# A change to a kernel

A Trainium2 kernel in raw Bass. Each change is traced through the code before it is run; then its result is given, and at the end why.

## The inputs

From the reference program:

~~~python
D_MODEL = 1024
BATCH = 1
SEQ = 512
DEPTH = 2
N_EVEN = (DEPTH + 1) // 2
N_ODD = DEPTH // 2
NORM_EPS = 1e-6
D_FF = 4 * D_MODEL
LRU_WIDTH = D_MODEL // 2
LRU_BLOCKS = 8
LRU_BLOCK = LRU_WIDTH // LRU_BLOCKS
CONV_WIDTH = 4
LRU_C = 8.0
RWKV_WIDTH = D_MODEL // 2
RWKV_HEAD = 64
RWKV_HEADS = RWKV_WIDTH // RWKV_HEAD
DECAY_LORA = 64
AAA_LORA = 64
GATE_LORA = 128
RWKV_LN_EPS = 64e-5
RWKV_COLS = 3 * RWKV_WIDTH + DECAY_LORA + AAA_LORA + GATE_LORA
AB_IN = 2 * LRU_WIDTH + RWKV_COLS
RET_HEADS = 4
RET_QK = D_MODEL
RET_V = 2 * D_MODEL
RET_DK = RET_QK // RET_HEADS
RET_DV = RET_V // RET_HEADS
RET_CHUNK = 128
RET_EPS = 1e-6
ROPE_BASE = 10000.0
RET_IN = 2 * RET_QK + 2 * RET_V
kernel_name = "hybrid_rglru_rwkv7_retention_trunk"
~~~

The reference program's inputs, by name, type and shape:

~~~text
x: float32 [1, 512, 1024]
norm_mix_pre: float32 [2, 1024]
norm_mix_post: float32 [2, 1024]
norm_ffn_pre: float32 [2, 1024]
norm_ffn_post: float32 [2, 1024]
ffn_w_in: float32 [2, 1024, 4096]
ffn_w_out: float32 [2, 4096, 1024]
ab_w_in: float32 [1, 1024, 2816]
ab_w_out: float32 [1, 1024, 1024]
lru_conv_w: float32 [1, 4, 512]
lru_conv_b: float32 [1, 512]
lru_wa: float32 [1, 8, 64, 64]
lru_ba: float32 [1, 512]
lru_wx: float32 [1, 8, 64, 64]
lru_bx: float32 [1, 512]
lru_lambda: float32 [1, 512]
rwkv_mu: float32 [1, 1792]
rwkv_w0: float32 [1, 512]
rwkv_w2: float32 [1, 64, 512]
rwkv_a0: float32 [1, 512]
rwkv_a2: float32 [1, 64, 512]
rwkv_g2: float32 [1, 128, 512]
rwkv_k_k: float32 [1, 512]
rwkv_k_a: float32 [1, 512]
rwkv_r_k: float32 [1, 512]
rwkv_ln_w: float32 [1, 512]
rwkv_ln_b: float32 [1, 512]
ret_w_in: float32 [1, 1024, 6144]
ret_w_out: float32 [1, 2048, 1024]
~~~

## The kernel

This version passes the check below. Parts that the changes do not touch are left out, as marked.

~~~python
from contextlib import ExitStack
import numpy as np
import concourse.bass as bass
from concourse import mybir
F32 = mybir.dt.float32
F32R = mybir.dt.float32r
ALU = mybir.AluOpType
ACT = mybir.ActivationFunctionType
P = 128
D = 1024
T = 512
KT = D // P
# ... lines 13 to 15 left out
C = 64
NCH = T // C
# ... lines 18 to 73 left out
SERIES_OF = {name: (group, k, len(names.split())) for group, names in SERIES.items()
             for k, name in enumerate(names.split())}
def constants():
    c = np.zeros((P, NCONST), np.float32)
    row, col = np.arange(P)[:, None] % C, np.arange(C)[None, :]
# ... lines 79 to 83 left out
    for at, r, k in ((K_D16T, col, row), (K_D16, row, col)):
# ... lines 85 to 107 left out
def trunk_kernel(nc, x, weights, pairs, vectors, const, ret_const, last_gain, out):
    with ExitStack() as ctx:
        def sb(name, cols, dt=F32):
            return ctx.enter_context(nc.sbuf_tensor(name, [P] + (cols if isinstance(cols, list) else [cols]), dt))
        sems = {}
        def S(name):
            name = SERIES_OF.get(name, (name,))[0]
            if name not in sems:
                sems[name] = ctx.enter_context(nc.semaphore(name))
            return sems[name]
# ... lines 118 to 147 left out
        class Place:
            def __init__(self, at=start):
                self.at = at
            def __call__(self, name, cols, dt=F32):
                cols = cols if isinstance(cols, list) else [cols]
                t = nc.alloc_sbuf_tensor_at(name, [P] + cols, dt, offset=self.at)
                self.at += (int(np.prod(cols)) * 4 + 31) // 32 * 32
# ... lines 155 to 157 left out
        sq, sums, hn = norm("sq", [KT, T]), norm("sums", [2, T]), norm("hn", [2, T])
# ... lines 159 to 161 left out
        W = [ab(f"W{i}", T) if i not in (4, 5, 10) else None for i in range(12)]
        unit_squared, z_r, z_x = ab("unit_squared", [2, T]), ab("z_r", [2, T]), ab("z_x", [2, T])
        W[4], W[10] = unit_squared[:, 0, :], unit_squared[:, 1, :]
        W[5], Rd = z_r[:, 0, :], z_r[:, 1, :]
        Zt, X2 = z_x[:, 0, :], z_x[:, 1, :]
        yH, yL = ([ab(f"{n}{i}", [2, T], F32R) for i in range(2)] for n in ("yH", "yL"))
        Bt, Kt, Vt, ARB, ARK, O = (ab(n, T) for n in ("Bt", "Kt", "Vt", "ARB", "ARK", "O"))
        bonus, gout, mixdiff = (ab(n, T) for n in ("bonus", "gout", "mixdiff"))
        lora, gate_in, lax, Uag = (ab(n, T) for n in ("lora", "gate_in", "lax", "Uag"))
# ... lines 171 to 199 left out
        SC_AT, NSC = [0, 512, 896, 1152], 1280
# ... lines 201 to 206 left out
        bank = [twin[i // 2][:, i % 2 * T:(i % 2 + 1) * T] for i in range(8)]
# ... lines 208 to 217 left out
        def table(k):
            return cst[:, k:k + C][:, None, :].to_broadcast([P, NCH, C])
# ... lines 220 to 255 left out
        def columns(c, j, rows=KT, width=2 * P):
            return [wtile(c, k, j * P, width) for k in range(rows)]
        def units(pe, use, banks, ws, xs, left=0, tile_ready=None, part=None):
            for b in banks if part is None or part[0] == 0 else ():
# ... lines 260 to 262 left out
            for k, (xh, xl) in enumerate(xs):
                if part is not None and not part[0] <= k < part[1]:
# ... lines 265 to 267 left out
                for b, w in zip(banks, ws):
# ... lines 269 to 271 left out
                    if first and left > 0:
                        mm.then_inc(S("chunk_left"), 1)
                    mm = pe.matmul(bank[b][:], wh, xl, start=False, stop=False)
                    if first and left > 1:
# ... lines 276 to 279 left out
        def token_sums(pe, b, src, first, last):
            for t in range(TT):
                mm = pe.matmul(bank[b][:, t:t + 1], src[:, t * P:(t + 1) * P], ones1, start=(first and t == 0),
                               stop=(last and t == TT - 1), skip_group_check=True)
# ... lines 284 to 418 left out
        def out_by_token_pe(pe, use, c, done):
            for n, banks in enumerate(TOKEN_BANKS):
# ... lines 421 to 424 left out
                for half in range(2):
                    cj = c + 4 + 2 * n + half
                    chunk_ready(pe, cj)
                    for t, b in enumerate(banks):
# ... lines 429 to 441 left out
        def out_by_token_act(act, use, c, q):
            for n, banks in enumerate(TOKEN_BANKS):
                split_hi(act, c + 6 + 2 * n)
                for t, b in enumerate(banks):
# ... lines 446 to 458 left out
        def out_by_token_dve(dve, use, c, q):
# ... lines 460 to 467 left out
            for n, banks in enumerate(TOKEN_BANKS):
                split_lo(dve, c + 6 + 2 * n)
                for t, b in enumerate(banks):
# ... lines 471 to 497 left out
        def ffn_pe(pe, use, c0, m, layer):
            for q in range(QUARTERS):
                done = 8 * QUARTERS * layer + 8 * q
                c = c0 + 8 * q
                def a_tile(kt):
                    pe.wait_ge(S("a_lo"), done + kt + 1)
                for j in range(0, 8 if layer else 16, 2):
# ... lines 505 to 518 left out
                    for k in range(2):
                        left = 0 if k else 2 if q == 0 and j == 4 else 1
                        units(pe, use, [(j + k) % 4], [columns(cj, k)], X if j < 8 else A, left,
# ... lines 522 to 536 left out
        def ffn_act(act, use, c0, m, layer):
            for q in range(QUARTERS):
                done = 8 * QUARTERS * layer + 8 * q
                for j in range(8 if layer else 16):
# ... lines 541 to 548 left out
                    if j % 2 == 0 and (q or j):
                        split_hi(act, c0 + 8 * q + j // 2 + 2)
                    if layer and q == 1 and j < 4:
                        turn_h_act(act, j)
                if layer:
                    out_by_token_act(act, use, c0 + 8 * q, q)
            if not layer:
                post_root_act(act, m)
        def ffn_dve(dve, use, c0, m, layer):
            dve.wait_ge(S("rb_ready"), m + 1)
            for q in range(QUARTERS):
                done = 8 * QUARTERS * layer + 8 * q
                for j in range(8 if layer else 16):
# ... lines 562 to 569 left out
                        dve.wait_ge(S(f"acc_free{b}"), u)
                        nc.vector.tensor_tensor(squared[:, j % 2, :], relu[:, j % 2, :], relu[:, j % 2, :],
                                                ALU.mult).then_inc(S("a_square"), 1)
                        dve.wait_ge(S("a_square"), done + j + 1)
                        dve.wait_ge(S("a_hi"), done + j + 1)
                        nc.vector.tensor_tensor(AL[:, j, :], squared[:, j % 2, :], AH[:, j, :],
                                                ALU.subtract).then_inc(S("a_lo"), 1)
                    else:
                        add_to_f(dve, use, b, j - 8, q == 0)
                        if q == QUARTERS - 1 and j in (12, 14):
                            post_sum_dve(dve, m, j // 2 - 6)
                    if j % 2 == 0 and (q or j):
                        split_lo(dve, c0 + 8 * q + j // 2 + 2)
                if layer:
                    out_by_token_dve(dve, use, c0 + 8 * q, q)
        UNITS = {"k": (0, 1), "r": (0, 0), "v": (1, 0), "ax": (1, 1), "ag": (2, 0)}
        ROWS = (slice(0, C), slice(C, P))
        def in_bank(name, pair):
            if pair == 0 and name in ("k", "r"):
                return 2 if name == "k" else 7
            return 1 if name in ("r", "v") else 0
        def in_unit(pe, use, name, pair, part=(0, KT)):
            k, half = UNITS[name]
            c = in_chunk(pair) + k
            new = name in ("k", "ax", "ag")
            if new and part[0] == 0 and c != 1:
                chunk_ready(pe, c)
            units(pe, use, [in_bank(name, pair)], [columns(c, half, KT, P if name == "ag" else 2 * P)], X,
                  1 if new and part[0] == 0 and (name != "k" or pair == 0) else 0, part=part)
        def in_evac(dve, use, name, pair):
            b = in_bank(name, pair)
            n = use.next(b)
            dve.wait_ge(S(f"acc_full{b}"), n)
            if pair:
                dve.wait_ge(*nth({"r": "r_mixed", "k": "k_mixed", "v": "v_mixed", "ax": "lru_in",
                                  "ag": "ya_ready"}[name], pair))
            dst = {"r": Ur[:, 1:], "k": Uk[:, 1:], "v": Uv[:, 1:], "ax": Uax[:, 3:], "ag": Uag[:]}[name]
            nc.vector.tensor_tensor(dst, bank[b][:], rB[:], ALU.mult).then_inc(S(f"acc_free{b}"), 1)
            dve.wait_ge(S(f"acc_free{b}"), n)
        CH = [(i, par, j) for i in range(NCH // 2) for par in range(2) for j in range(2)]
        def square(half, i):
            at = half * (T // 2) + i * C
            return slice(at, at + C)
        def vectors_to_t(pe, pr, lhsT, rhs, signal, left=0):
            for n, (i, par, j) in enumerate(CH):
                rows, cols = ROWS[j], slice((2 * i + par) * C, (2 * i + par + 1) * C)
                mm = pe.matmul(bank[2 * pr + j][ROWS[par], i * C:(i + 1) * C], lhsT[rows, cols], rhs[rows, cols],
                               start=True, stop=True)
                if left and n == 0:
                    mm.then_inc(S("chunk_left"), 1)
            mm.then_inc(S(signal), 1)
        def two_sums(pr, j, par, i):
            return bank[2 * pr + j][ROWS[par], :].rearrange("p (w x) -> p w x", w=2)[:, :, i * C:(i + 1) * C]
        def two_vectors_to_t(pe, pr, lhsT, rhs, signal):
            for i, par, j in CH:
                rows, cols = ROWS[j], slice((2 * i + par) * C, (2 * i + par + 1) * C)
                mm = pe.matmul(two_sums(pr, j, par, i), lhsT[rows, cols], rhs[rows, :, cols], start=True, stop=True)
            mm.then_inc(S(signal), 1)
        def two_turned(pe, pr, lhsT, rhs, signal):
            for i, par, j in CH:
                rows, cols = ROWS[j], square(par, i)
                mm = pe.matmul(two_sums(pr, j, par, i), lhsT[rows, cols], rhs[rows, :, cols], start=True, stop=True)
            mm.then_inc(S(signal), 1)
        def by_token(pe, b, vector, signal):
            for i in range(NCH // 2):
                mm = pe.transpose(bank[b][:, i * P:(i + 1) * P], vector[:, i * P:(i + 1) * P], eye)
            mm.then_inc(S(signal), 1)
        def vectors_to_n(pe, b, lhsT, rhs, signal):
            for i, par, j in CH:
                rows, cols = ROWS[j], slice((2 * i + par) * C, (2 * i + par + 1) * C)
                mm = pe.matmul(bank[b][rows, square(par, i)], lhsT[rows, cols], rhs[rows, cols], start=True, stop=True)
            mm.then_inc(S(signal), 1)
        def turned(pe, pr, lhsT, rhs, signal):
            for i, par, j in CH:
                rows, cols = ROWS[j], square(par, i)
                mm = pe.matmul(bank[2 * pr + j][ROWS[par], i * C:(i + 1) * C], lhsT[rows, cols], rhs[rows, cols],
                               start=True, stop=True)
            mm.then_inc(S(signal), 1)
        def kept(pe, b, lhsT, rhs, signal):
            for i, par, j in CH:
# ... lines 650 to 655 stand in the diff
            return t[:].rearrange("p (b x) -> p b x", b=2)
        def blocks_of_twin(pr, w=0):
            return twin[pr][:].rearrange("p (b x t) -> p b x t", b=2, t=C)[:, :, w * NCH // 2:(w + 1) * NCH // 2, :]
        def blocks(t):
            return t[:].rearrange("p (b i t) -> p b i t", b=2, t=C)
        def by_parity(t):
            return t[:].rearrange("p (i b t) -> p b i t", b=2, t=C)
        def table4(k):
            return cst[:, k:k + C][:, None, None, :].to_broadcast([P, 2, NCH // 2, C])
        def head_sums(pe, b, src, signal):
            for t in range(TT):
                mm = pe.matmul(bank[b][:, 2 * t:2 * t + 2], src[:, t * P:(t + 1) * P], head1,
                               start=(t == 0), stop=(t == TT - 1), skip_group_check=True)
            mm.then_inc(S(signal), 1)
        def head_spread(pe, b, src, signal):
            for t in range(TT):
                for j, rows in enumerate(ROWS):
                    mm = pe.matmul(bank[b][rows, t * P:(t + 1) * P],
                                   src[:, 2 * t + j:2 * t + j + 1].to_broadcast([P, C]), eye,
                                   start=True, stop=True)
            mm.then_inc(S(signal), 1)
        LAST = PAIRS - 1
        def out_bank(m, pair):
            return (2, 5, 6, 7, 1, 0, 4, 3)[m] if pair == LAST else (1, 0, 3, 4)[m % 4] if pair == LAST - 1 else (m + 1) % 2
        def y_tile(pe, pair):
            def ready(k):
                pe.wait_ge(S("yb_lo" if k else "ya_lo"), pair + 1)
            return ready
        def out_units(pe, use, pair, ms=range(KT)):
            c = out_chunk(pair)
            if 0 in ms:
                chunk_ready(pe, c)
            y = pair % 2
            ws = [[wtile(c, k, m * P, D) for k in range(2)] for m in range(KT)]
            ys = [(yH[y][:, k, :], yL[y][:, k, :]) for k in range(2)]
            if pair == LAST:
                units(pe, use, [out_bank(m, pair) for m in range(4)], ws[:4], ys, 1, y_tile(pe, pair))
            for m in ms:
                if pair < LAST or m >= 4:
                    units(pe, use, [out_bank(m, pair)], [ws[m]], ys, 1 if m == 0 and pair < LAST - 1 else 0,
                          y_tile(pe, pair) if m == 0 else None)
        def front_pe(pe, use, p):
            def need(*names):
                for name in names:
                    pe.wait_ge(*nth(name, p + 1))
            def was(*names):
                for name in names:
                    pe.wait_ge(*nth(name, p))
            def low_ranks():
                w = pp[p % 2]
                pe.wait_ge(S(f"pp_loaded{p % 2}"), 16 * (p // 2) + 16)
                pe.matmul(bank[3][:], w[0:C, P_W2A2:P_W2A2 + P], lora[0:C, :], start=True, stop=True).then_inc(S("lin_w"), 1)
                pe.matmul(bank[4][:], w[C:P, P_W2A2:P_W2A2 + P], lora[C:P, :], start=True, stop=True).then_inc(S("lin_a"), 1)
            if p == PAIRS:
                out_units(pe, use, LAST - 1, (0,))
                was("ys")
                pe.matmul(bank[5][:], heads, Zt[:], start=True, stop=True).then_inc(S("y_sum"), 1)
                out_units(pe, use, LAST - 1, (1, 2))
                was("yc_sq")
                head_sums(pe, 6, ARK, "y_var")
                out_units(pe, use, LAST - 1, (3, 4))
                was("ln_inv")
                head_spread(pe, 7, lninv, "ln_spread")
                out_units(pe, use, LAST - 1, (5, 6, 7))
                was("yn")
                out_units(pe, use, LAST)
                return
            if p == 0:
                pe.wait_ge(S("half_lo"), 2)
                in_unit(pe, use, "k", 0, (0, 4))
                chunk_ready(pe, 1)
                in_unit(pe, use, "k", 0, (4, KT))
                pe.wait_ge(S("lora_ready"), 1)
                low_ranks()
            else:
                low_ranks()
                was("ys")
                pe.matmul(bank[5][:], heads, Zt[:], start=True, stop=True).then_inc(S("y_sum"), 1)
                in_unit(pe, use, "k", p, (0, 3))
                was("yc_sq")
                head_sums(pe, 6, ARK, "y_var")
                in_unit(pe, use, "k", p, (3, KT))
                was("ln_inv")
                head_spread(pe, 7, lninv, "ln_spread")
            in_unit(pe, use, "r", p, (0, 4))
            need("kk_sq")
            head_sums(pe, 6, W[7], "kk_sum")
            in_unit(pe, use, "r", p, (4, KT))
            need("kk_inv")
            if p:
                was("yc")
            head_spread(pe, 5, kkinv, "kk_spread")
            in_unit(pe, use, "ax", p)
            need("rk_ready")
            if p:
                was("yn")
            pe.matmul(bank[7][:], heads, W[3][:], start=True, stop=True).then_inc(S("rk_sum"), 1)
            pe.wait_ge(S("lora_ready"), 2)
            pe.matmul(bank[2][:], pp[p % 2][:, P_G2:P_G2 + P], gate_in[:], start=True, stop=True).then_inc(S("lin_g"), 1)
            in_unit(pe, use, "v", p)
            need("lru_in", "decay_rate", "iclr")
            pe.wait_ge(S("gate_blocks"), 4 * p + 4)
            pe.matmul(bank[3][:], BDa[:], lax[:], start=True, stop=True).then_inc(S("gate_r"), 1)
            pe.matmul(bank[4][:], BDx[:], lax[:], start=True, stop=True).then_inc(S("gate_i"), 1)
            in_unit(pe, use, "ag", p)
            if 0 < p < LAST:
                out_units(pe, use, p - 1)
        def chunks_pe(pe, use, p):
            def need(*names):
                for name in names:
                    pe.wait_ge(*nth(name, p + 1))
            need("z_ready", "b_ready", "kk_spread", "bonus")
            vectors_to_t(pe, 3, W[5], W[6], "azb", 1)
            need("lru_i", "rd_ready")
            two_vectors_to_t(pe, 2, W[6], z_r, "azb_t")
            pe.wait_ge(S("acc_free1"), use.now(1))
            vectors_to_n(pe, 1, W[6], W[5], "azb_n")
            need("nn", "nt", "g_out", "lru_r")
            turned(pe, 1, W[0], W[1], "m2")
            need("o")
            turned(pe, 3, W[1], W[0], "m2_t")
            need("nt_n")
            by_token(pe, 1, W[5], "z_turned")
            need("m2_s", "m2_ts")
            turned(pe, 1, W[10], W[9], "m4")
            need("e1")
            two_turned(pe, 3, W[9], unit_squared, "e2")
            need("arb")
            two_vectors_to_t(pe, 2, W[7], z_r, "azk_t")
            need("m4_s", "m4_ts", "m4_i")
            turned(pe, 1, W[0], W[11], "m8")
            need("e2_s")
            turned(pe, 3, W[1], W[10], "e4")
            need("z_by_token")
            by_token(pe, 1, W[2], "v_turned")
            need("m8_i", "e4_s")
            turned(pe, 1, W[9], W[5], "e8")
            need("azk", "v_by_token")
            kept(pe, 1, W[8], Vt, "x2")
            need("dt_s")
            turned(pe, 3, W[2], O, "po")
            turned(pe, 1, O, W[2], "po_t")
            need("x2_s", "ark")
            two_turned(pe, 2, W[2], z_x, "yz")
            by_token(pe, 1, W[7], "k_turned")
            need("po_s", "po_ts")
            kept(pe, 6, W[0], W[1], "po2")
            need("yz_s", "ipt")
            kept(pe, 7, W[4], W[10], "t1z")
            need("yx_s")
            kept(pe, 2, W[4], W[11], "t1x")
            need("k_by_token")
            by_token(pe, 1, W[6], "b_turned")
            need("t1z_s", "ip2")
            turned(pe, 2, W[8], W[0], "w1")
            need("t1x_s")
            turned(pe, 3, W[8], W[1], "w2")
            need("w1_s", "b_by_token")
# ... lines 814 to 856 stand in the diff
                for name in names:
                    act.wait_ge(*nth(name, p + 1))
            def was(*names):
                for name in names:
                    act.wait_ge(*nth(name, p))
            def evac(name, dst, b, ready, func=ACT.Copy, **kw):
                need(name)
                nc.scalar.activation(dst[:], bank[b][:], func, **kw).then_inc(S(ready), 1)
            if p:
                was("y_heads")
                nc.scalar.activation(by_parity(Zt), blocks_of_twin(3), ACT.Copy).then_inc(S("ys"), 1)
            if p < PAIRS:
                act.wait_ge(S(f"pp_loaded{p % 2}"), 16 * (p // 2) + 16)
                evac("lin_w", W[3], 3, "decay_rate", ACT.Sigmoid, bias=pv(Q_W0, p))
                evac("lin_a", W[4], 4, "iclr", ACT.Sigmoid, bias=pv(Q_A0, p))
            if p:
                was("yc")
                nc.scalar.activation(ARK[:], Vt[:], ACT.Square).then_inc(S("yc_sq"), 1)
                was("y_var")
                nc.scalar.activation(lnroot[:], bank[6][:, 0:8], ACT.Sqrt, bias=epsc[:, 1:2],
                                     scale=1.0 / C).then_inc(S("ln_root"), 1)
            if p < PAIRS:
                if p == 0:
                    need("k_mixed")
                    nc.scalar.activation(W[7][:], W[1][:], ACT.Square, scale=pv(Q_KK, p)).then_inc(S("kk_sq"), 1)
                need("cumlog")
                nc.scalar.activation(W[9][:], W[5][:], ACT.Exp, scale=EXP_HALF).then_inc(S("dec_inv"), 1)
                nc.scalar.activation(W[8][:], W[5][:], ACT.Exp, scale=-EXP_HALF).then_inc(S("dec"), 1)
                need("cumlog_before")
                nc.scalar.activation(W[10][:], W[6][:], ACT.Exp, scale=-EXP_HALF).then_inc(S("dec_before"), 1)
                if p:
                    need("k_mixed")
                    nc.scalar.activation(W[7][:], W[1][:], ACT.Square, scale=pv(Q_KK, p)).then_inc(S("kk_sq"), 1)
                need("kk_floor")
                nc.scalar.activation(kkroot[:], kkm[:], ACT.Sqrt).then_inc(S("kk_root"), 1)
                if p:
                    split_hi(act, 4 * p + 2)
            if p:
                was("yb_ready")
                nc.scalar.activation(yH[(p - 1) % 2][:, 1, :], Zt[:], ACT.Copy).then_inc(S("yb_hi"), 1)
            if p < PAIRS:
                split_hi(act, 4 * p + 3)
                if p:
                    was("yb_ready")
                evac("lin_g", gout, 2, "g_out")
                evac("gate_r", ARB, 3, "lru_r", ACT.Sigmoid, bias=pv(Q_BA, p))
                evac("gate_i", Bt, 4, "lru_i", ACT.Sigmoid, bias=pv(Q_BX, p))
                need("lru_r")
                nc.scalar.activation(Kt[:], ARB[:], ACT.Tanh, scale=sp[:, 10, p:p + 1]).then_inc(S("lru_tanh"), 1)
                need("lru_tanh")
                nc.scalar.activation(ARB[:], ARB[:], ACT.Exp, scale=sp[:, 11, p:p + 1]).then_inc(S("lru_a"), 1)
                nc.scalar.activation(Kt[:], Kt[:], ACT.Sqrt).then_inc(S("lru_root"), 1)
                need("lru_scale")
                nc.scalar.activation(Uag[:], Uag[:], ACT.Gelu_apprx_tanh).then_inc(S("gelu"), 1)
                if p in FILLED:
                    ya_high(act, p)
                    split_hi(act, 4 * p + 4)
        FILLED = range(1, LAST)
        def ya_high(act, p):
            act.wait_ge(*nth("ya_ready", p + 1))
            nc.scalar.activation(yH[p % 2][:, 0, :], Bt[:], ACT.Copy).then_inc(S("ya_hi"), 1)
        def chunks_act(act, use, p):
            def need(*names):
                for name in names:
                    act.wait_ge(*nth(name, p + 1))
            def evac(name, dst, pr, ready):
                need(name)
                nc.scalar.activation(halves(dst), of_twin(pr), ACT.Copy).then_inc(S(ready), 1)
            def evac_bank(name, dst, b, ready):
                need(name)
                nc.scalar.activation(dst[:], bank[b], ACT.Copy).then_inc(S(ready), 1)
            def evac_tokens(name, dst, b, ready):
                need(name)
                nc.scalar.activation(blocks(dst), by_parity(bank[b]), ACT.Copy).then_inc(S(ready), 1)
            evac("m2", W[9], 1, "m2_s")
            evac_tokens("z_turned", Zt, 1, "z_by_token")
            evac("m4", W[11], 1, "m4_s")
            need("e2")
            nc.scalar.activation(halves(W[0]), of_twin(3, 1), ACT.Copy).then_inc(S("m4_ts"), 1)
            need("azk_t")
            evac("e4", W[5], 3, "e4_s")
            evac_tokens("v_turned", Vt, 1, "v_by_token")
# ... lines 939 to 946 left out
            evac_tokens("k_turned", Kt, 1, "k_by_token")
            evac_bank("t1z", W[0], 7, "t1z_s")
            evac_tokens("b_turned", Bt, 1, "b_by_token")
# ... lines 950 to 961 left out
        def front_dve(dve, use, p):
# ... lines 963 to 968 left out
            def conv():
                nc.vector.tensor_scalar(lax[:], Uax[:, 0:T], pv(Q_CW, p), pv(Q_CB, p), ALU.mult, ALU.add).then_inc(S("conv"), 1)
                for k in range(1, 4):
                    dve.wait_ge(S("conv"), 3 * p + k)
                    nc.vector.scalar_tensor_tensor(lax[:], Uax[:, k:k + T], pv(Q_CW + k, p), lax[:], ALU.mult,
                                                   ALU.add).then_inc(S("lru_in" if k == 3 else "conv"), 1)
            def normalized():
                was("ln_spread", "yc")
                nc.vector.tensor_tensor(O[:], Vt[:], bank[7][:], ALU.mult).then_inc(S("yn"), 1)
# ... lines 978 to 988 left out
            def head_centred():
                was("ys", "y_sum")
                nc.vector.scalar_tensor_tensor(Vt[:], bank[5][:], -1.0 / C, Zt[:], ALU.mult,
# ... lines 992 to 1060 left out
            for dst, k in ((BDa, P_WA), (BDx, P_WX)):
                for j, rows in enumerate(ROWS):
                    nc.vector.tensor_copy(dst[rows, j * C:(j + 1) * C],
                                          pp[p % 2][rows, k:k + C]).then_inc(S("gate_blocks"), 1)
# ... lines 1065 to 1067 left out
            in_evac(dve, use, "v", p)
            need("b_ready")
            shift_mix(dve, p, "v")
            need("rk_sum", "v_mixed")
            nc.vector.tensor_tensor(bonus[:], W[2][:], bank[7][:], ALU.mult).then_inc(S("bonus"), 1)
            need("lru_i", "lru_in")
            nc.vector.tensor_tensor(Bt[:], Bt[:], lax[:], ALU.mult).then_inc(S("lru_iu"), 1)
            in_evac(dve, use, "ag", p)
            need("lru_a", "lru_root")
            nc.vector.scalar_tensor_tensor(Kt[:], ARB[:], 1.0, Kt[:], ALU.add, ALU.mult).then_inc(S("lru_scale"), 1)
            if p in FILLED:
                adds(0)
                lru_drive(dve, p)
                adds(1)
                lru_scan(dve, p)
                adds(2)
                ya_out(dve, p)
                adds(3)
                ya_low(dve, p)
                adds(4, 5, 6, 7)
        def lru_drive(dve, p):
            dve.wait_ge(*nth("lru_scale", p + 1))
            dve.wait_ge(*nth("lru_iu", p + 1))
            nc.vector.tensor_tensor(Kt[:], Kt[:], Bt[:], ALU.mult).then_inc(S("lru_drive"), 1)
        def lru_scan(dve, p):
            dve.wait_ge(*nth("lru_drive", p + 1))
            nc.vector.tensor_tensor_scan(Bt[:], ARB[:], Kt[:], 0.0, ALU.mult, ALU.add).then_inc(S("lru_h"), 1)
        def ya_out(dve, p):
            dve.wait_ge(*nth("lru_h", p + 1))
            dve.wait_ge(*nth("gelu", p + 1))
            nc.vector.tensor_tensor(Bt[:], Bt[:], Uag[:], ALU.mult).then_inc(S("ya_ready"), 1)
        def ya_low(dve, p):
            dve.wait_ge(*nth("ya_hi", p + 1))
            nc.vector.tensor_tensor(yL[p % 2][:, 0, :], Bt[:], yH[p % 2][:, 0, :], ALU.subtract).then_inc(S("ya_lo"), 1)
        def chunks_dve(dve, use, p):
            def need(*names):
                for name in names:
                    dve.wait_ge(*nth(name, p + 1))
            def masked(dst, pr, k, name, ready, w=0):
                need(name)
                nc.vector.tensor_tensor(blocks(dst), blocks_of_twin(pr, w), table4(k), ALU.mult).then_inc(S(ready), 1)
            def unit_added(dst, pr, name, ready):
                need(name)
                nc.vector.tensor_tensor(blocks(dst), blocks_of_twin(pr), table4(K_EYE2), ALU.add).then_inc(S(ready), 1)
            def copied(dst, pr, name, ready):
                need(name)
                nc.vector.tensor_copy(halves(dst), of_twin(pr)).then_inc(S(ready), 1)
            masked(W[1], 3, K_D16, "azb", "nn")
            masked(W[0], 2, K_D16T, "azb_t", "nt")
            masked(O, 3, K_O, "azb", "o")
            need("azb_n")
            nc.vector.tensor_tensor(chunked(W[4]), chunked(bank[1]), table(K_D16T), ALU.mult).then_inc(S("nt_n"), 1)
            copied(W[10], 3, "m2_t", "m2_ts")
            need("lru_iu")
            masked(lax, 2, K_LE, "azb_t", "arb", 1)
            need("m4_s")
            unit_added(W[1], 1, "m4", "m4_i")
            need("m4_ts", "nt_i", "e2")
            nc.vector.tensor_tensor(blocks(W[10]), blocks_of_twin(3), blocks(W[3]), ALU.add).then_inc(S("e2_s"), 1)
            masked(W[8], 2, K_LT, "azk_t", "azk")
            unit_added(W[9], 1, "m8", "m8_i")
            masked(ARK, 2, K_LE, "azk_t", "ark", 1)
            if p in FILLED:
                split_lo(dve, 4 * p + 4)
            else:
                lru_drive(dve, p)
                lru_scan(dve, p)
                ya_out(dve, p)
            copied(W[1], 1, "po_t", "po_ts")
            unit_added(W[4], 1, "po_t", "ipt")
            if p not in FILLED:
                ya_low(dve, p)
            need("po2")
            nc.vector.tensor_tensor(chunked(W[8]), chunked(bank[6]), table(K_EYE2), ALU.add).then_inc(S("ip2"), 1)
            need("t1x")
            nc.vector.tensor_copy(W[1][:], bank[2][:]).then_inc(S("t1x_s"), 1)
            copied(W[9], 3, "w2", "w2_s")
            unit_added(W[11], 1, "gg", "g_s")
            need("qq", "rd_ready")
            nc.vector.tensor_tensor(blocks(W[10]), by_parity(Rd), blocks_of_twin(2), ALU.add).then_inc(S("q_s"), 1)
# ... lines 1148 to 1154 stand in the diff
            if p:
                split_lo(dve, 4 * p + 5)
        def chunks_pool(pool, p):
            pool.wait_ge(*nth("nt", p + 1))
            nc.gpsimd.tensor_tensor(chunked(W[3]), chunked(W[0]), table(K_EYE2), ALU.add).then_inc(S("nt_i"), 1)
            pool.wait_ge(*nth("nt_n", p + 1))
            nc.gpsimd.tensor_tensor(chunked(W[4]), chunked(W[4]), table(K_EYE2), ALU.add).then_inc(S("e1"), 1)
        def front_pool(pool, p):
            if p and p + 1 < PAIRS:
                pool.wait_ge(*nth("y_affine", p))
                pool.dma_start(pp[(p + 1) % 2][:], pairs[p + 1]).then_inc(S(f"pp_loaded{(p + 1) % 2}"), 16)
        def mixers_ab(eng, use, front, chunks):
            for p in range(PAIRS):
                front(eng, use, p)
                chunks(eng, use, p)
            front(eng, use, PAIRS)
        def last_out_pe(pe, use):
            post_norm_pe(pe, 0)
        def last_out_act(act, use):
            for m in range(KT):
                square_f(act, 0, m, use, out_bank(m, LAST))
            split_hi(act, FFN0_CHUNK + 1)
            post_root_act(act, 0)
        def last_out_dve(dve, use):
            for m in range(KT):
                add_to_f(dve, use, out_bank(m, LAST), m, False)
                if m in (4, 6):
                    post_sum_dve(dve, 0, m // 2 - 2)
            split_lo(dve, FFN0_CHUNK + 1)
        def ab_uses(use):
            for j in range(2):
                use.next(j)
            for p in range(PAIRS):
                for name in UNITS:
                    use.next(in_bank(name, p))
                for m in range(KT if p else 0):
                    use.next(out_bank(m, p - 1))
        def ret_out_banks(hd):
            return [2, 3, 4, 5, 0, 1, 6, 7] if hd == RET_LAST else [2, 3, 4, 5] * 2
        def ret_pe(pe, use, m):
            for hd in range(RET_HEADS):
                n4 = 4 * hd
                c = RET_AT[hd]
                qH, kH = qkH[hd % 2]
                qL, kL = qkL[hd % 2]
                cols = [columns(c, 0), columns(c, 1), columns(c + 1, 0), columns(c + 1, 1)]
                if hd == 0:
                    chunk_ready(pe, c + 1)
                    ready = x_tiles(pe, m)
                    units(pe, use, [0, 1, 6, 7], cols, X, 1, ready, (0, 6))
                    pre_sums_pe(pe, m)
                    units(pe, use, [0, 1, 6, 7], cols, X, 0, ready, (6, 7))
                    pre_spread_pe(pe, m)
                    units(pe, use, [0, 1, 6, 7], cols, X, 0, ready, (7, 8))
                    pe.wait_ge(S("rb_ready"), m + 1)
                else:
                    chunk_ready(pe, c)
                    units(pe, use, [0, 1], cols[0:2], X, 1)
                    chunk_ready(pe, c + 1)
                    pe.wait_ge(S("y_ready"), n4)
                    units(pe, use, [6], cols[2:3], X, 1)
                    units(pe, use, [7], cols[3:4], X)
                    pe.wait_ge(S("y_gated"), n4)
                    for b in (2, 3, 4, 5):
                        pe.wait_ge(S(f"acc_free{b}"), use.now(b))
                for half in range(2):
                    cv = c + 2 + half
                    chunk_ready(pe, cv)
                    for k in range(4):
                        kt = half * 4 + k
                        wh, wl = (w[cv % RING][:, k * T:(k + 1) * T] for w in (WH, WL))
                        for t in range(TT):
                            tok = slice(t * P, (t + 1) * P)
                            mm = pe.matmul(bank[2 + t][:], XH[:, kt, tok], wh, start=(kt == 0), stop=False)
                            if k == 0 and t == 0:
                                mm.then_inc(S("chunk_left"), 1)
                            mm = pe.matmul(bank[2 + t][:], XH[:, kt, tok], wl, start=False, stop=False)
                            if k == 0 and t == 0 and half == 0 and hd == 0:
                                mm.then_inc(S("chunk_left"), 1)
                            mm = pe.matmul(bank[2 + t][:], XL[:, kt, tok], wh, start=False, stop=(kt == KT - 1))
# ... lines 1235 to 1253 left out
                for E in range(4):
                    dv = slice(E * P, (E + 1) * P)
                    for J in range(TT):
                        to, at = bank[2 + E][:, J * P:], slice(SC_AT[J], SC_AT[J] + T - J * P)
                        if E == 0:
                            pe.wait_ge(S("s_lo"), n4 + J + 1)
                        pe.matmul(to, VH[:, J, dv], SH[:, at], start=(J == 0), stop=False, skip_group_check=True)
                        pe.matmul(to, VH[:, J, dv], SL[:, at], start=False, stop=False, skip_group_check=True)
                        mm = pe.matmul(to, VL[:, J, dv], SH[:, at], start=False, stop=(J == TT - 1),
                                       skip_group_check=True)
# ... lines 1264 to 1286 left out
                if hd == RET_LAST:
                    for half in range(2):
# ... lines 1289 to 1292 left out
                        for own in range(2):
                            chunk_ready(pe, co + own)
                            for i, j in enumerate(js):
# ... lines 1296 to 1358 left out
        def ret_dve(dve, use, m):
# ... lines 1360 to 1365 left out
            for hd in range(RET_HEADS):
# ... lines 1367 to 1376 left out
                for i, dst in enumerate(qk[here]):
# ... lines 1378 to 1485 left out
        def _(pool):
# ... lines 1487 to 1492 left out
            for p in range(2):
                pool.dma_start(pp[p][:], pairs[p]).then_inc(S(f"pp_loaded{p}"), 16)
# ... lines 1495 to 1534 left out
        def _(act):
# ... lines 1536 to 1561 left out
            for m, run, c0, layer, kind in ((1, ffn_act, FFN0_CHUNK, 0, 2), (2, ret_act, RET_CHUNK0, 1, 0),
                                            (3, ffn_act, FFN1_CHUNK, 1, 2)):
                pre_tiles_act(act, m, layer, kind)
                split_hi(act, c0 + 2)
# ... lines 1566 to 1569 left out
                else:
                    ffn_act(act, use, c0, m, layer)
        @block.vector
        def _(dve):
# ... lines 1574 to 1619 left out
            for j, (U, dst) in enumerate(((Ur, lora), (Uk, gate_in))):
# ... lines 1621 to 1634 left out
            for m, c0, layer, kind, post, pre in ((1, FFN0_CHUNK, 0, 2, (0, 3), (1, 0)), (2, RET_CHUNK0, 1, 0, (1, 1), (1, 2)),
                                                  (3, FFN1_CHUNK, 1, 2, None, None)):
                pre_sums_dve(dve, m)
                split_lo(dve, c0 + 2)
# ... lines 1639 to 1641 left out
                else:
                    ffn_dve(dve, use, c0, m, layer)
                if post:
                    residual_dve(dve, m, post, pre)
def tile_rows(w, rows, cols):
    part = w[rows, cols]
    k = part.shape[0] // P
    return part.reshape(k, P, part.shape[1]).transpose(1, 0, 2).reshape(P, -1)
def weight_stream(a):
# ... lines 1651 to 1654 left out
    chunks = [tile_rows(ab_in, every, s(2 * W2 + 3 * W2, 2 * P))]
    def pair_in(p):
        col = {"ax": p * P, "ag": W2 + p * P, "r": 2 * W2 + p * P, "k": 3 * W2 + p * P, "v": 4 * W2 + p * P}
        for one, two in (("r", "k"), ("v", "ax")):
            both = np.concatenate([ab_in[:, s(col[one], P)], ab_in[:, s(col[two], P)]], axis=1)
            chunks.append(tile_rows(both, every, every))
        ag = tile_rows(ab_in, every, s(col["ag"], P))
        chunks.append(np.concatenate([ag, ag], axis=1))
    def pair_out(p):
        rows = np.concatenate([ab_out[s(p * P, P)], ab_out[s(W2 + p * P, P)]], axis=0)
        chunks.append(tile_rows(rows, every, every))
# ... lines 1666 to 1670 left out
    def mlp(layer):
        w1, w2 = a["ffn_w_in"][layer], a["ffn_w_out"][layer]
        for q in range(QUARTERS):
            for j in range(4):
                chunks.append(tile_rows(w1, every, s(q * D + j * 2 * P, 2 * P)))
            for j in range(4):
                if layer:
                    chunks.append(tile_rows(w2, s(q * D + j % 2 * T, T), s(j // 2 * T, T)))
                else:
                    chunks.append(tile_rows(w2, s(q * D, D), s(j * 2 * P, 2 * P)))
    mlp(0)
    r_in, r_out = a["ret_w_in"][0], a["ret_w_out"][0]
    def ret_out(hd, half):
        chunks.append(tile_rows(r_out, s(hd * T, T), s(half * T, T)))
    for hd in range(RET_HEADS):
        chunks.append(tile_rows(r_in, every, s(hd * 2 * P, 2 * P)))
        chunks.append(tile_rows(r_in, every, s(D + hd * 2 * P, 2 * P)))
        for half in range(2):
            chunks.append(tile_rows(r_in, s(half * D // 2, D // 2), s(2 * D + hd * T, T)))
        for half in range(2):
            chunks.append(tile_rows(r_in, every, s(4 * D + hd * T + half * 2 * P, 2 * P)))
# ... lines 1692 to 1696 left out
    return np.stack(chunks)
# ... lines 1698 to 1701 left out
        columns = [a["rwkv_w0"][0][s], a["rwkv_a0"][0][s], a["rwkv_k_k"][0][s], a["rwkv_k_a"][0][s],
                   a["rwkv_r_k"][0][s], *(a["lru_conv_w"][0][i][s] for i in range(4)), a["lru_conv_b"][0][s],
                   a["lru_ba"][0][s], a["lru_bx"][0][s], a["rwkv_ln_w"][0][s], a["rwkv_ln_b"][0][s]]
# ... lines 1705 to 1716 left out
def kernel(**inputs):
# ... lines 1718 to 1721 left out
    arrays = {
        "x_fm": np.ascontiguousarray(a["x"][0].T),
        "weights": np.ascontiguousarray(weight_stream(a)),
        "pairs": np.ascontiguousarray(pair_tables(a)),
# ... lines 1726 to 1736 left out
~~~

## The check

Each version is built for the chip and then run in the instruction-level simulator with its race detector on. The run must end, and the outputs must be finite and agree with the reference within bounds. A version can fail by a data race, a semaphore race, a deadlock, NaN or inf, wrong values, a read of memory that it has not written, or a refusal by the build. The simulator fills memory that was never written with NaN and refuses most reads of bytes that still belong to an earlier tile.

## Change 1, to the kernel above

~~~diff
--- before.py
+++ after.py
@@ -650,6 +650,8 @@
                 rows, cols = ROWS[j], square(par, i)
                 mm = pe.matmul(bank[b][rows, cols], lhsT[rows, cols], rhs[rows, cols], start=True, stop=True)
             mm.then_inc(S(signal), 1)
+        def state_bank(c):
+            return 1 + c % 4
         def of_twin(pr, w=0):
             return twin[pr][:].rearrange("p (b x) -> p b x", b=2)[:, :, w * T // 2:(w + 1) * T // 2]
         def halves(t):
@@ -814,43 +816,46 @@
             turned(pe, 1, W[7], Bt, "gg")
             turned(pe, 2, W[7], lax, "qq")
             need("w2_s", "k_by_token")
-            def over_tokens(c):
-                i, par = c // 2, c % 2
-                rows = ROWS[par]
-                for j in range(2):
-                    cols = square(j, i)
-                    if c < NCH - 1:
-                        to = bank[1 + par][ROWS[j], i * C:(i + 1) * C]
-                        pe.matmul(to, Bt[rows, cols], W[9][rows, cols], start=True, stop=False)
-                        mm = pe.matmul(to, Kt[rows, cols], Vt[rows, cols], start=False, stop=(c == 0))
-                if c == 0:
-                    mm.then_inc(S("state_full"), 1)
-                for j in range(2):
-                    cols = square(j, i)
-                    to = bank[6 + par][ROWS[j], i * C:(i + 1) * C]
-                    pe.matmul(to, W[9][rows, cols], lax[rows, cols], start=True, stop=False)
-                    mm = pe.matmul(to, Vt[rows, cols], ARK[rows, cols], start=False, stop=(c == 0))
-                mm.then_inc(S("over_tokens"), 1)
-            over_tokens(0)
+            def over_tokens(chunks, pairs):
+                for n, (left, right) in enumerate(pairs):
+                    for j in range(2):
+                        for c in chunks:
+                            i, par = c // 2, c % 2
+                            rows, cols = ROWS[par], square(j, i)
+                            state = left is Bt or left is Kt
+                            to = bank[state_bank(c)] if state else bank[6 + par]
+                            mm = pe.matmul(to[ROWS[j], i * C:(i + 1) * C], left[rows, cols], right[rows, cols],
+                                           start=(n == 0 and (state or i == 0)), stop=(n == 1 and c == 0),
+                                           skip_group_check=not state)
+                return mm
+            def to_state(*chunks):
+                return over_tokens(chunks, ((Bt, W[9]), (Kt, Vt)))
+            to_state(0).then_inc(S("state_full"), 1)
+            for c in range(0, NCH, 2):
+                mm = over_tokens((c, c + 1), ((W[9], lax), (Vt, ARK)))
+            mm.then_inc(S("output_tokens"), 1)
             need("g_s")
-            over_tokens(1)
+            to_state(1).then_inc(S("state_tokens"), 1)
             need("q_s")
+            to_state(2, 3).then_inc(S("state_tokens"), 1)
+            pe.wait_ge(S("output_tokens"), p + 1)
             for c in range(1, NCH):
                 i, par = c // 2, c % 2
                 prev = slice((c - 1) * C, c * C)
-                pe.wait_ge(S("over_tokens"), NCH * p + c + 1)
+                pe.wait_ge(S("state_tokens"), NCH // 2 * p + i + 1)
                 pe.wait_ge(S("state"), (NCH - 1) * p + c)
                 if c < NCH - 1:
                     for rows in ROWS:
-                        mm = pe.matmul(bank[1 + par][rows, i * C:(i + 1) * C], W[11][rows, square(par, i)], W[3][rows, prev],
-                                       start=False, stop=True)
+                        mm = pe.matmul(bank[state_bank(c)][rows, i * C:(i + 1) * C], W[11][rows, square(par, i)],
+                                       W[3][rows, prev], start=False, stop=True)
                     mm.then_inc(S("state_full"), 1)
                 for rows in ROWS:
                     mm = pe.matmul(bank[6 + par][rows, i * C:(i + 1) * C], W[3][rows, prev], W[10][rows, square(par, i)],
-                                   start=False, stop=True)
-                if c < NCH - 1:
-                    pe.wait_ge(S("over_tokens"), NCH * p + c + 1)
-                    over_tokens(c + 1)
+                                   start=False, stop=True, skip_group_check=True)
+                if c == 2:
+                    to_state(4, 5).then_inc(S("state_tokens"), 1)
+                if c == 4:
+                    to_state(6).then_inc(S("state_tokens"), 1)
             mm.then_inc(S("y_heads"), 1)
         def front_act(act, use, p):
             def need(*names):
@@ -1148,7 +1153,7 @@
             need("pc_ready")
             for c in range(NCH - 1):
                 dve.wait_ge(S("state_full"), (NCH - 1) * p + c + 1)
-                nc.vector.tensor_scalar(W[3][:, c * C:(c + 1) * C], bank[1 + c % 2][:, c // 2 * C:(c // 2 + 1) * C],
+                nc.vector.tensor_scalar(W[3][:, c * C:(c + 1) * C], bank[state_bank(c)][:, c // 2 * C:(c // 2 + 1) * C],
                                         PC[:, c:c + 1], None, ALU.mult).then_inc(S("state"), 1)
             if p not in FILLED:
                 split_lo(dve, 4 * p + 4)
~~~

### Trace

1. The diff, in order.
 - `state_bank(c)` is new and returns `1 + c % 4`; state sums had alternated over banks 1 and 2.
 - `over_tokens` is rewritten to take chunks and operand pairs. State sums go to banks 1 to 4, outputs to banks 6 and 7; `start`, `stop` and `skip_group_check` change.
 - The semaphore `over_tokens` gives way to `output_tokens` and `state_tokens`. All output token products move ahead of `need("g_s")`.
 - The chunk loop waits on `state_tokens`, with one wait on `output_tokens` before it, and issues `to_state(4, 5)` at c == 2 and `to_state(6)` at c == 4.
 - The DVE state read takes `bank[state_bank(c)]`.

2. Map. NCH is 8. Chunks 0 to 6 use state banks 1, 2, 3, 4, 1, 2, 3, at columns i*64 with i = 0, 0, 1, 1, 2, 2, 3. `turned(pe, pr, ...)` writes banks 2*pr and 2*pr+1: "gg" 2 and 3, "qq" 4 and 5, "w2" 6 and 7.

3. Are the banks free when first written? Bank 1 last held "b_turned", and `need("w1_s", "b_by_token")` covers it. Bank 2 is written by `to_state(1)` after `need("g_s")`, the completion of the only printed read of "gg". Banks 3 and 4 are written by `to_state(2, 3)`, after both g_s and q_s; q_s is the read of twin 2. Banks 6 and 7 held "po2", "t1z" and "w2"; ip2, t1z_s and w2_s are waited for earlier. While the outputs run there, DVE works on g_s and q_s in banks 2 to 5. No shared bank.

4. Are the output products early with respect to their operands? They read W[9], lax, Vt and ARK for all chunks. Each is produced by one whole-tile instruction (w2_s, arb, v_by_token, ark), and the needs for all four stand above. The old `over_tokens(0)` had the same prerequisites, and rows 64 to 127 come from those same instructions. Kt and Bt come whole from k_by_token and b_by_token. Closed by those waits.

5. Do the written bits survive in banks 6 and 7? The flag is `start=(n == 0 and (state or i == 0))`.
 - Trip c = 0, 1, n = 0: j = 0 starts bank 6 and bank 7 on partitions 0-63, j = 1 on 64-127. Per the Trainium skill's PSUM page a starting matmul clears the bits of the whole 2 KiB bank over the quadrants written, then sets those of its own columns. n = 1 adds.
 - Trip c = 2, 3: start is False, and columns 64-127 have clear bits, so n = 0 overwrites and n = 1 adds.
 - Trip c = 6, 7: the same at columns 192-255.
 No later start touches banks 6 or 7 in this phase, so each `W[3]` by `W[10]` product, start False, adds onto set bits. This is the page's idiom of a start on the first matmul only, with disjoint columns. Chunk 0 never gets a third product, since its previous state is empty.

6. Do state starts clear a neighbour's pending bits? Banks 1 to 4 hold one open chunk each. `to_state(4, 5)` starts banks 1 and 2 after loop trip c = 2. Chunk 0 closed with `stop=(n == 1 and c == 0)`, and chunk 1 closed in trip c = 1. `to_state(6)` starts bank 3 after trip 4; chunk 2 closed in trip 2. Bank 4 holds only chunk 3. Nothing open is cleared, and the group check, left on for state, meets closed groups.

7. Could DVE still read a bank PE rewrites? At c = 2 PE has passed `pe.wait_ge(S("state"), (NCH - 1) * p + c)`, 7p+2, so reads of chunks 0 and 1 (banks 1, 2) are done; DVE may read chunk 2 in bank 3 meanwhile. At c = 4 state is at least 7p+4, so bank 3's read of chunk 2 is done; DVE may be reading bank 1 for chunk 4 while PE writes bank 3. Final products for c write a bank whose own read waits for `state_full`. At c = 7 the wait for 7p+7 covers all seven reads, so the next pair's `low_ranks` on banks 3 and 4 follows them.

8. Counts. `state_tokens` gains four per pair: (1), (2,3), (4,5), (6). The wait is `NCH // 2 * p + i + 1`: c = 1 needs 4p+1; c = 2, 3 need 4p+2; c = 4, 5 need 4p+3, issued at the end of trip 2; c = 6, 7 need 4p+4, issued at the end of trip 4. Every increment precedes its wait on PE. `output_tokens` gains one, waited at p+1. `state_full` gains 1 + 6 = 7, what DVE counts. All increments of each come from PE, whose matmuls complete in program order by the TensorE page. The names hidden in lines 18 to 73 are not shown; nothing printed shares the new names.

9. Row tiles: can two PE writes from different row tiles meet in one bank and quadrant? The PSUM page says that raises a collision when the row tiles are of one tiling mode and nothing orders the two writes.
 - Output tokens: even chunks use rows 0-63 into bank 6, odd ones rows 64-127 into bank 7, so each bank sees one row tile. The recurrence uses both row tiles there, but after the `output_tokens` wait.
 - State tokens: chunk 2 into bank 3 and chunk 3 into bank 4, one row tile each. The final products use the other tile for one half, after the `state_tokens` wait.
 - Reuse: chunk 5, from rows 64-127, writes partitions 0-63 of bank 2, where chunk 1's final product came from rows 0-63. Chunk 1's `state_full` preceded the DVE read whose `state` PE awaited at c = 2. Chunk 6 in bank 3 is ordered likewise by the wait at c = 4.
 - The two halves of a final product lie in different quadrants.

10. Python details: `left is Bt` and `left is Kt` test handles passed in unchanged, and `right` keeps the old pairing. `mm` at loop end is the last output product of c = 7, as `to_state` does not rebind it; `y_heads` therefore lands last. Operands remain SBUF into PSUM with 64 columns per matmul.

11. Weighing. The riskiest access is `to_state(4, 5)` rewriting banks 1 and 2 with fresh starts while the recurrence runs; `pe.wait_ge(S("state"), (NCH - 1) * p + c)` at c = 2 closes it for DVE reads and PE row tiles alike. The shared output banks rest on the single start at i == 0, which the loop order issues first. What remains is unseen: a leftover user of `over_tokens` in omitted lines, or a checker detail. The forecast is that the version passes.

Verdict before the run: it passes the check (chance of passing: 91 in 100).

### Result

The version passed the check.

## Why change 1 passed

A near version failed with a data race:

~~~text
PsumBankConflict: PSUM bank conflict (core 0): PE WRITE(bank6) and the earlier PE WRITE(bank6) both use PSUM bank 7, partitions 0-31, and nothing orders them: the earlier instruction is PE instruction #581 and engine PE is only synchronized with PE instructions through #578. PSUM collision: two Tensor Engine matmuls from different row tiles (stationary operands at SBUF partitions 0 and 64, tiling mode 64x64) write the same PSUM bank quadrant (partitions 0-63 and 0-63) without ordering. The PE array runs different row tiles of one tiling mode concurrently; on trn2 this is NRT error 1004 (PSUM_COLLISION) at 4 or more fp32 columns per matmul and silently wrong sums at 1-2 columns.
[cut]
~~~

From that version to this one:

~~~diff
--- before.py
+++ after.py
@@ -817,27 +817,31 @@
             turned(pe, 2, W[7], lax, "qq")
             need("w2_s", "k_by_token")
-            def over_tokens(c0, pairs):
+            def over_tokens(chunks, pairs):
                 for n, (left, right) in enumerate(pairs):
                     for j in range(2):
-                        for c in c0:
+                        for c in chunks:
                             i, par = c // 2, c % 2
                             rows, cols = ROWS[par], square(j, i)
-                            to = bank[6 + par] if right is lax or right is ARK else bank[state_bank(c)]
+                            state = left is Bt or left is Kt
+                            to = bank[state_bank(c)] if state else bank[6 + par]
                             mm = pe.matmul(to[ROWS[j], i * C:(i + 1) * C], left[rows, cols], right[rows, cols],
-                                           start=(n == 0), stop=(n == 1 and c == 0))
+                                           start=(n == 0 and (state or i == 0)), stop=(n == 1 and c == 0),
+                                           skip_group_check=not state)
                 return mm
-            def to_state(*c0):
-                return over_tokens(c0, ((Bt, W[9]), (Kt, Vt)))
-            def to_output(*c0):
-                return over_tokens(c0, ((W[9], lax), (Vt, ARK)))
+            def to_state(*chunks):
+                return over_tokens(chunks, ((Bt, W[9]), (Kt, Vt)))
             to_state(0).then_inc(S("state_full"), 1)
-            to_output(0, 1)
+            for c in range(0, NCH, 2):
+                mm = over_tokens((c, c + 1), ((W[9], lax), (Vt, ARK)))
+            mm.then_inc(S("output_tokens"), 1)
             need("g_s")
-            to_state(1).then_inc(S("over_tokens"), 1)
+            to_state(1).then_inc(S("state_tokens"), 1)
             need("q_s")
+            to_state(2, 3).then_inc(S("state_tokens"), 1)
+            pe.wait_ge(S("output_tokens"), p + 1)
             for c in range(1, NCH):
                 i, par = c // 2, c % 2
                 prev = slice((c - 1) * C, c * C)
-                pe.wait_ge(S("over_tokens"), NCH // 2 * p + i + 1)
+                pe.wait_ge(S("state_tokens"), NCH // 2 * p + i + 1)
                 pe.wait_ge(S("state"), (NCH - 1) * p + c)
                 if c < NCH - 1:
@@ -848,8 +852,9 @@
                 for rows in ROWS:
                     mm = pe.matmul(bank[6 + par][rows, i * C:(i + 1) * C], W[3][rows, prev], W[10][rows, square(par, i)],
-                                   start=False, stop=True)
-                if par and c < NCH - 1:
-                    to_state(*range(c + 1, min(c + 3, NCH - 1)))
-                    to_output(c + 1, c + 2).then_inc(S("over_tokens"), 1)
+                                   start=False, stop=True, skip_group_check=True)
+                if c == 2:
+                    to_state(4, 5).then_inc(S("state_tokens"), 1)
+                if c == 4:
+                    to_state(6).then_inc(S("state_tokens"), 1)
             mm.then_inc(S("y_heads"), 1)
         def front_act(act, use, p):
~~~

The easiest place to break is banks 6 and 7. Odd chunks' output products have stationary operands in SBUF rows 64-127 and write partitions 0-63 of bank 7 when j is 0. The recurrence's first half writes the same quadrants from rows 0-63. Two row tiles of one tiling mode must not write one bank quadrant unordered; both the message and the PSUM page of the Trainium skill say so.

Here all output products are issued before the loop, and `pe.wait_ge(S("output_tokens"), p + 1)` stands before the first recurrence product. Inside the loop each half of banks 6 and 7 keeps one row tile, since only `to_state` is added there and it writes banks 1 to 4. A single `start` at `i == 0` leaves the later columns' bits clear, so the moved products accumulate correctly.

The near version issued `to_output(c + 1, c + 2)` inside the loop. At c = 1 the recurrence writes bank 7 from row 0; then `to_output(2, 3)` writes chunk 3 there from row 64, with no wait between. That pair fits the message's bank, partitions and stationary rows; counting matmuls alone, #578 would end `to_state(1)`, two state products follow, and #581 is the first output product.

The trace in hindsight. The forecast was right. Step 9 decided it: it asked about row tiles meeting in one bank quadrant and closed banks 6 and 7 with the `output_tokens` wait, the fault the near version shows. Step 11 ranked `to_state(4, 5)` as the riskiest access instead; its ordering by the `state` wait at c = 2 holds too. The recounted banks, columns and semaphore values agree with the code. Step 8 rested on left-out lines 18 to 73 for the new names. The pass settles, for the simulator, step 11's doubts about a leftover user of `over_tokens` and a checker detail; no run on a chip is shown.

To carry over. When matmuls are moved around a recurrence, list for each PSUM bank quadrant the SBUF start row of every stationary operand that writes it, and find a semaphore wait or an explicit drain between any two of one tiling mode that differ; in-order completion on the Tensor Engine is neither.
